# A change to a kernel

A Trainium2 kernel in raw Bass. Each change is traced through the code before it is run; then its result is given, and at the end why.

## The inputs

From the reference program:

~~~python
D_MODEL = 1024
BATCH = 1
SEQ = 1024
DEPTH = 1
DEC_BATCH = 8
DEC_SEQ = 16
PAST_LEN = 512
CHUNK = 64
Q_BLOCK = 128
N_HEADS = 8
QK_NOPE = 64
QK_ROPE = 32
V_HEAD = 64
Q_LORA = 256
KV_LORA = 128
ROPE_THETA = 10000.0
MLA_SCALE = (QK_NOPE + QK_ROPE) ** -0.5
CONV_WIDTH = 512
CONV_K = 3
MIX_WIDTH = N_HEADS * V_HEAD + CONV_WIDTH
IN_WIDTH = Q_LORA + KV_LORA + QK_ROPE + 3 * CONV_WIDTH
SPLITS = [Q_LORA, Q_LORA + KV_LORA, Q_LORA + KV_LORA + QK_ROPE,
          Q_LORA + KV_LORA + QK_ROPE + CONV_WIDTH, Q_LORA + KV_LORA + QK_ROPE + 2 * CONV_WIDTH]
N_MEM = 256
X_HEADS = 4
X_HEAD_DIM = D_MODEL // X_HEADS
X_SCALE = X_HEAD_DIM ** -0.5
N_GROUPS = 4
EXPERTS_PER_GROUP = 8
N_EXPERTS = N_GROUPS * EXPERTS_PER_GROUP
TOP_K = 2
D_EXPERT = 512
MOE_BLOCK = 128
ALPHA = (2 * DEPTH) ** 0.25
BETA = (8 * DEPTH) ** -0.25
LN_EPS = 1e-5
RMS_EPS = 1e-6
kernel_name = "hybrid_mla_shortconv_hiermoe_stream_step"
~~~

The reference program's inputs, by name, type and shape:

~~~text
x_prompt: float32 [1, 1024, 1024]
x_sample: float32 [8, 16, 1024]
cache_kv_latent: float32 [1, 8, 512, 128]
cache_k_rope: float32 [1, 8, 512, 32]
cache_conv: float32 [1, 8, 2, 512]
cache_mem_k: float32 [1, 8, 256, 4, 256]
cache_mem_v: float32 [1, 8, 256, 4, 256]
mem_prompt: float32 [1, 256, 1024]
w_in: float32 [1, 1024, 1952]
q_norm_g: float32 [1, 256]
kv_norm_g: float32 [1, 128]
w_uq: float32 [1, 256, 768]
w_ukv: float32 [1, 128, 1024]
conv_w: float32 [1, 3, 512]
w_out: float32 [1, 1024, 1024]
ln1_g: float32 [1, 1024]
ln1_b: float32 [1, 1024]
w_xq: float32 [1, 1024, 1024]
w_xk: float32 [1, 1024, 1024]
w_xv: float32 [1, 1024, 1024]
w_xo: float32 [1, 1024, 1024]
ln2_g: float32 [1, 1024]
ln2_b: float32 [1, 1024]
w_router_group: float32 [1, 1024, 4]
b_router_group: float32 [1, 4]
w_router_expert: float32 [1, 1024, 32]
b_router_expert: float32 [1, 4, 8]
w_exp_gate: float32 [1, 32, 1024, 512]
w_exp_up: float32 [1, 32, 1024, 512]
w_exp_down: float32 [1, 32, 512, 1024]
ln3_g: float32 [1, 1024]
ln3_b: float32 [1, 1024]
~~~

## The kernel

This version passes the check below. Parts that the changes do not touch are left out, as marked.

~~~python
import concourse.bass as bass
from concourse import mybir
from contextlib import ExitStack, contextmanager
def consts_table():
    import numpy as np
    p = np.arange(128)
    ident = np.eye(128, dtype=np.float32)
    tri = (p[:, None] < p[None, :]).astype(np.float32)
    ones = np.ones((128, 128), np.float32)
    half = 16
    inv = (np.float32(10000.0) ** (-np.arange(half, dtype=np.float32) / np.float32(half))).astype(np.float32)
    rope = np.zeros((128, 9, 64), np.float32)
# ... lines 13 to 21 left out
class Count:
    def __init__(self, name):
        self.name, self.fixed, self.local, self.turn = name, 0, 0, None
    def next(self, by=1):
        self.local += by
        return by
    def value(self):
        own = self.fixed + self.local
        return own if self.turn is None else own + self.turn[0] * self.turn[1]
# ... lines 31 to 36 left out
def encoder_layer_kernel(nc, A, O):
    f32, f32r, i32, u32 = mybir.dt.float32, mybir.dt.float32r, mybir.dt.int32, mybir.dt.uint32
    ALU, ACT, AX = mybir.AluOpType, mybir.ActivationFunctionType, mybir.AxisListType
    ds = bass.ds
    P, D, NT, PT = 128, 1024, 9, 8
    NB, ROWS, PAST = 8, 16, 512
    H, DN, DR, DV = 8, 64, 32, 64
    HW = DN + DR
    QL, KL, CW = 256, 128, 512
    INW = QL + KL + DR + 3 * CW
    XH, XD, MEM = 4, 256, 256
# ... lines 48 to 50 left out
    MLA_SCALE, X_SCALE = float(HW) ** -0.5, float(XD) ** -0.5
# ... lines 52 to 54 left out
    FAR = -1e30
# ... lines 56 to 73 left out
    def by_rows(name):
        return A[name].rearrange("l (k p) n -> p (l k) n", p=P)
# ... lines 76 to 89 left out
    with ctx:
        def sb(name, shape, dt=f32):
            return ctx.enter_context(nc.sbuf_tensor(name, shape, dt))[tuple(slice(None) for _ in shape)]
        def sem(name):
            return ctx.enter_context(nc.semaphore(name))
        tables = sb("tables", [P, 3 * P + NT * 64 + P + 2 * NT])
        ident, tri, ones = (tables[:, i * P:(i + 1) * P] for i in range(3))
# ... lines 97 to 127 left out
        ARENA, ROUNDED = 47872, 30720
# ... lines 129 to 132 left out
        LOWS, LAST_LOW = 39168 + 2 * D, 7 * 2 * INW + INW
        x_low = []
# ... lines 135 to 139 left out
        rounded = sb("rounded", [P, ROUNDED], f32r)
        beside = sb("beside", [P, ARENA - ROUNDED])
        mixTs = beside[:, 46336 - ROUNDED:46336 - ROUNDED + 4 * P].rearrange("p (k c) -> p k c", k=4)
        def area(at, *dims):
            n = 1
            for d in dims:
                n *= d
            assert at + n <= ARENA, (at, dims)
            got, names = arena[:, at:at + n], "abc"[:len(dims)]
            if len(dims) == 1:
                return got
            return got.rearrange(f"p ({' '.join(names)}) -> p {' '.join(names)}",
                                 **{c: d for c, d in zip(names, dims)})
        def pair(at, *dims):
            n = 1
# ... lines 155 to 168 stand in the diff
        mem, memT, memk = area(37120, 2, D), area(39168, 2, KT, P), area(41216, 2, D)
        memv_first, memkT_first = area(39168, 2, D), area(37120, KT, MEM)
        w_xk, w_xv = area(15616, KT, D), area(23808, KT, D)
        def high(c):
            return rounded[:, c * 2 * D:c * 2 * D + D]
        def low(c):
            return rounded[:, c * 2 * D + D:(c + 1) * 2 * D]
        w_in_high = [rounded[:, k * 2 * INW:k * 2 * INW + INW] for k in range(KT)]
        w_in_low = [rounded[:, k * 2 * INW + INW:(k + 1) * 2 * INW] for k in range(KT - 1)] + [w_in_last]
# ... lines 178 to 197 stand in the diff
        wq_raw = [(ring[k % 6], *((0, 112) if k < 6 else (k - 5, 32))) for k in range(KT)]
        wo_raw = [(ring[k % 4], *((3, 80) if k < 4 else (k - 4, (128, 48, 48, 96)[k - 4]))) for k in range(KT)]
        rows_hi, rows_lo = ([rounded[:, 20480 + u * 2048 + half * D:20480 + u * 2048 + half * D + D] for u in (0, 1)] for half in (0, 1))
        x1T = rounded[:, 20480:24576].rearrange("p (u s k c) -> p s k u c", u=2, s=2, k=KT)
        gain1, shift1 = area(KEEP, D), area(KEEP + D, D)
        xr, res = pair(VAL, D), pair(VAL + 2048, D)
        cv0, cv1 = area(VAL + 8192, 4, CW), area(39168, 4, CW)
# ... lines 205 to 228 left out
        at = [36864]
# ... lines 230 to 243 left out
        at[0] = 47360
# ... lines 245 to 257 left out
        gain3, shift3 = area(WA + 9 * D, D), area(WA + 10 * D, D)
        yk = [area(WA + (11 + 2 * t) * D, 2, D) for t in range(NT)]
# ... lines 260 to 263 left out
        T = [ctx.enter_context(nc.psum_tensor(f"T{u}", [P, 1024], f32)) for u in (0, 1)]
# ... lines 265 to 275 stand in the diff
        sumsq_ready, rrms_ready, gates_ready = (sem(n) for n in ("sumsq_ready", "rrms_ready", "gates_ready"))
# ... lines 277 to 279 left out
        gb_out, lat_out, u_out, q_out = ([sem(f"{n}{u}") for u in (0, 1)] for n in ("gb_out", "lat_out", "u_out", "q_out"))
# ... lines 281 to 286 stand in the diff
        sq_in, sq_ps, sq_ready, wukT_ready = (sem(n) for n in ("sq_in", "sq_ps", "sq_ready", "wukT_ready"))
# ... lines 288 to 335 left out
        def _(sp):
            for u in (0, 1):
                sp.sem_inc(gb_out[u], 16)
                sp.sem_inc(lat_out[u], 32)
                sp.sem_inc(u_out[u], 16)
                sp.sem_inc(q_out[u], 16)
            sp.dma_start(ident, A["tables"][:, 0:P]).then_inc(mem_in, 16)
# ... lines 343 to 349 stand in the diff
            load_w_in(0)
            load_w_in(1)
            sp.dma_start(tables[:, P:], A["tables"][:, P:]).then_inc(consts_in, 16)
# ... lines 353 to 355 left out
            for dst, src in ((q_gain, A["q_norm_g"]), (kv_gain, A["kv_norm_g"]), (b_router[:, 0:NG], A["b_router_group"]),
                             (b_router[:, NG:], A["b_router_expert"].rearrange("l g e -> l (g e)"))):
                sp.dma_start(dst, src.to_broadcast([P, dst.shape[1]])).then_inc(consts_in, 16)
            sp.dma_start(w_router[:, :, 0:NG], by_rows("w_router_group")).then_inc(consts_in, 16)
            sp.dma_start(w_router[:, :, NG:], by_rows("w_router_expert")).then_inc(consts_in, 16)
# ... lines 361 to 364 left out
            sp.dma_start(mem_k_out, memk).then_inc(mem_out, 16)
# ... lines 366 to 371 stand in the diff
            sp.dma_start(memkT_dram, memkT_first.rearrange("p k c -> p (k c)")).then_inc(mem_out, 16)
            sp.wait_ge(mem_ps, 8)
# ... lines 374 to 380 stand in the diff
                for t, u, n in tiles:
                    sp.wait_ge(gates_ready, t + 1)
                    sp.dma_start(gb_dram[ds(t * P, P), :], gbs[u]).then_inc(gb_out[u], 16)
                for t, u, n in tiles:
                    sp.wait_ge(norm_done, t + 1)
                    sp.dma_start(tokens(lat_p, lat_s, t), ckvn[u]).then_inc(lat_out[u], 16)
                    sp.dma_start(tokens(kr_p, kr_s, t), krpad[u][:, DN:]).then_inc(lat_out[u], 16)
                for t, u, n in tiles:
                    sp.wait_ge(u_ready, t + 1)
                    if isinstance(t, int) and t == PT:
                        for b in range(NB):
                            sp.dma_start(us_dram[b, 2:, :], us[u][b * ROWS:(b + 1) * ROWS, :]).then_inc(edge_out, 16)
                        sp.sem_inc(u_out[u], 16)
                    else:
                        sp.dma_start(u_dram[ds(t * P + 2, P), :], us[u]).then_inc(u_out[u], 16)
                for t, u, n in tiles:
                    sp.wait_ge(q_turned, t + 1)
                    sp.dma_start(q_dram[ds(t * P, P), :], qrow[u]).then_inc(q_out[u], 16)
            with sp.Fori(0, 3) as j:
                for t, u, n in two(j):
                    sp.wait_ge(xT_ps, t + 1)
                    sp.dma_start(x_a[u], x_p[ds((t + 2) * P, P), :]).then_inc(x_in[u], 16)
                store_rows(two(j))
            sp.wait_ge(xT_ps, 7)
# ... lines 405 to 418 stand in the diff
                sp.wait_ge(lat_out[u], 32 + 32 * uses)
                sp.wait_ge(u_out[u], 16 + 16 * uses)
                sp.wait_ge(gb_out[u], 16 + 16 * uses)
            sp.wait_ge(conv_ps, NT)
# ... lines 423 to 431 stand in the diff
                sp.dma_start(w_out_raw[k], w_out_rows[:, k, :]).then_inc(win_lo_in, 16)
            sp.dma_start(q_s, q_dram[PT * P:, :].rearrange("p (h c) -> p h c", h=H)).then_inc(sq_in, 16)
            sp.dma_start(lat_all, cache_lat).then_inc(cache_in[0], 16)
            sp.dma_start(lat_new[0:ROWS, :, :], lat_s.rearrange("(b r) c -> r b c", r=ROWS)).then_inc(sq_in, 16)
            sp.wait_ge(edge_out, 16 * (2 + NB))
            sp.dma_start(conv_p, u_dram[PT * P:PT * P + 2, :]).then_inc(edge_out, 16)
# ... lines 438 to 444 stand in the diff
                w = (t + 1) % 2
# ... lines 446 to 466 left out
            for dst, name in ((gain1, "ln1_g"), (shift1, "ln1_b")):
                sp.dma_start(dst, A[name].to_broadcast([P, D])).then_inc(ln_in, 16)
# ... lines 469 to 491 left out
            sp.dma_start(gain2, A["ln2_g"].to_broadcast([P, D])).then_inc(ln_in, 16)
# ... lines 493 to 542 left out
            def load_down(e):
                sp.dma_start(w_raw[2], w_down[ds(e, 1), :, :, :].rearrange("e p k n -> p (e k n)")).then_inc(raw_in[2], 16)
# ... lines 545 to 566 left out
            sp.dma_start(gain3, A["ln3_g"].to_broadcast([P, D])).then_inc(ln_in, 16)
            sp.dma_start(shift3, A["ln3_b"].to_broadcast([P, D])).then_inc(ln_in, 16)
# ... lines 569 to 577 left out
            sp.wait_ge(edge_out, 16 * (4 + NB))
# ... lines 579 to 583 left out
        def _(pe):
            pe.sem_inc(ctx_ps, 2)
# ... lines 586 to 602 left out
            for k in range(KT):
                if k % 2 == 0:
                    pe.wait_ge(ring_in[k // 2], 16)
                for c in (0, 1):
# ... lines 607 to 613 stand in the diff
                transposes(out, memk[:, c, :], KT).then_inc(mem_ps, 1)
# ... lines 615 to 620 left out
            pe.wait_ge(mem_dve, 3)
# ... lines 622 to 628 stand in the diff
                    if u == 1:
                        pe.wait_ge(mem_act, 4)
                    for x, parts in ((x_high[u], (w_in_high, w_in_low)), (x_low[u], (w_in_high,))):
                        if x is x_low[u]:
# ... lines 633 to 641 left out
                for t, u, n in tiles:
# ... lines 643 to 649 left out
                    got.then_inc(conv_ps, 1)
                for t, u, n in tiles:
# ... lines 652 to 654 left out
                    nc.tensor.transpose(M[u][0:HW, 3 * P:4 * P], krpad[u], ident).then_inc(cT_ps, 1)
                for t, u, n in tiles:
                    pe.wait_ge(cqT_ready, t + 1)
                    pe.wait_ge(u_ready, t + 1)
                    for dst, c in ((M[u][:, 512:896], 0), (T[u][:, 0:384], 384)):
                        for k in (0, 1):
                            got = nc.tensor.matmul(dst, cqT[u][:, k, :], w_uq[:, k, c:c + 384], start=(k == 0), stop=(k == 1))
# ... lines 662 to 665 left out
            project(two(PT // 2 - 1))
# ... lines 667 to 677 stand in the diff
                dst = (T[0], M[0])[half]
                for i in range(4):
# ... lines 680 to 700 stand in the diff
                i = ORDER[n]
                pe.wait_ge(pT_ready, g + 2)
                pe.wait_ge(o_done, g + 1)
                o = M[1][:, (n % 2) * 512:(n % 2) * 512 + DV]
# ... lines 705 to 720 stand in the diff
                h, n = divmod(g, PT)
                pe.wait_ge(exp_done, g + 3)
# ... lines 723 to 734 stand in the diff
                    turn_queries(h + 1, 1)
# ... lines 736 to 740 left out
            for h in range(H):
                got = nc.tensor.transpose(M[0][0:HW, h * P:(h + 1) * P], q_s[:, h, :], ident)
            got.then_inc(sq_ps, 1)
            for h in range(H):
                got = nc.tensor.transpose(T[0][0:DN, h * P:(h + 1) * P], w_ukv[:, h, 0:DN], ident)
            got.then_inc(sq_ps, 1)
            pe.wait_ge(sq_ready, 1)
            pe.wait_ge(wukT_ready, 1)
# ... lines 749 to 755 stand in the diff
                for c in range(4):
                    nc.tensor.transpose(T[1][:, c * P:(c + 1) * P], lat_all[:, b, c * P:(c + 1) * P], ident)
                for c in range(4):
                    at = (4 * b + c) * DR
                    got = nc.tensor.transpose(T[1][0:HW, 512 + c * P:512 + (c + 1) * P], kr_all[:, at:at + HW], ident)
                got.then_inc(latb_ps, 1)
            def cache_scores(b):
# ... lines 763 to 769 left out
                nc.tensor.matmul(M[u][:, 0:PAST], q_rope, krTb[u][0:HW, :], start=False, stop=True).then_inc(sb_ps, 1)
            def turn_probs_of(b):
# ... lines 772 to 775 left out
                nc.tensor.transpose(T[0][0:ROWS, 512:512 + P], p_b[b % 2][:, PAST:], ident).then_inc(pTb_ps, 1)
            def weigh_cache(b):
# ... lines 778 to 781 left out
                nc.tensor.matmul(M[u][:, 0:P], lat_new[0:ROWS, b, :], pT_b[u][0:ROWS, 4, :], start=False, stop=True).then_inc(ctx_ps, 1)
# ... lines 783 to 799 left out
            pe.wait_ge(ctx_done, 2 + NB)
# ... lines 801 to 1147 left out
        def _(act):
            act.sem_inc(q_rows, 2)
            act.sem_inc(exp_done, 2)
# ... lines 1151 to 1172 left out
            def project(tiles):
# ... lines 1174 to 1180 left out
                for t, u, n in tiles:
                    act.wait_ge(conv_ps, t + 1)
                    act.wait_ge(u_out[u], 16 * n + 16)
                    nc.scalar.copy(us[u], T[u][:, 512:1024]).then_inc(gates_ready, 1)
                for t, u, n in tiles:
                    act.wait_ge(cT_ps, t + 1)
                    nc.scalar.copy(cqT[u].rearrange("p k c -> p (k c)"), M[u][:, 0:2 * P]).then_inc(cqT_ready, 1)
# ... lines 1188 to 1196 stand in the diff
                    nc.scalar.copy(qrow[u][:, 0:384], M[u][:, 512:896])
# ... lines 1198 to 1205 left out
            for u, uses in ((0, 5), (1, 4)):
                act.wait_ge(q_out[u], 16 + 16 * uses)
                act.wait_ge(lat_out[u], 32 + 32 * uses)
                act.wait_ge(u_out[u], 16 + 16 * uses)
# ... lines 1210 to 1229 stand in the diff
            act.wait_ge(sq_ps, 1)
            nc.scalar.mul(qTs[0:HW], M[0][0:HW, :].rearrange("p (h b r) -> p b h r", h=H, b=NB), MLA_SCALE).then_inc(sq_ready, 1)
            def turn_cache(b):
# ... lines 1233 to 1237 left out
                nc.scalar.copy(krTb[u][DN:HW, :], T[1][DN:HW, 512:1024]).then_inc(latb_ready, 1)
            def probs_turned(b):
                act.wait_ge(pTb_ps, b + 1)
                nc.scalar.copy(pT_b[b % 2][:, 0:4, :].rearrange("p c q -> p (c q)"), T[0][:, 0:512])
                nc.scalar.copy(pT_b[b % 2][0:ROWS, 4, :], T[0][0:ROWS, 512:512 + P]).then_inc(pTb_ready, 1)
            turn_cache(0)
            act.wait_ge(sq_ps, 3)
            nc.scalar.copy(qabs, M[1][:, :].rearrange("p (h b r) -> p b h r", h=H, b=NB)).then_inc(sq_ready, 1)
            turn_cache(1)
            act.wait_ge(win_lo_in, 16 + 16 * KT)
# ... lines 1248 to 1261 left out
            for t in range(NT):
# ... lines 1263 to 1268 left out
                if t == 5:
                    act.wait_ge(conv_ready, PT - 1)
                    for b in range(NB):
                        for k in range(3):
                            nc.scalar.dma_start(cv1[b * ROWS:(b + 1) * ROWS, k, :], us_dram[b, k:k + ROWS, :]).then_inc(conv_in[1], 16)
# ... lines 1274 to 1290 left out
            def queries(j, heads):
                for h in heads:
                    act.wait_ge(qT_ps, 2 * H + 4 * j + h + 1)
                    nc.scalar.mul(qxT_p[:, 2 * h:2 * h + 2, :].rearrange("p c q -> p (c q)"), T[h // 2][:, (h % 2) * 512:(h % 2 + 1) * 512],
                                  X_SCALE).then_inc(qT_ready, 1)
# ... lines 1296 to 1474 left out
        def _(dve):
            step = Count("dve")
            dve.sem_inc(o_done, 2)
            dve.sem_inc(pT_ready, 1)
            dve.sem_inc(ctx_done, 2)
            dve.sem_inc(logits_done, 2)
            def take_low(out, x, highs):
                return nc.vector.tensor_tensor(out, x, highs.bitcast(f32), ALU.subtract)
            def split_w_in(chunks):
                for k in chunks:
                    dve.wait_ge(w_high, k + 1)
                    take_low(w_in_low[k], w_in_raw[k % 3][0], w_in_high[k]).then_inc(w_low, 1)
            def turn_x(tiles):
                for t, u, n in tiles:
                    dve.wait_ge(xT_ready, t + 1)
                    take_low(x_low[u], T[u][:, :], x_high[u]).then_inc(xT_low, 1)
# ... lines 1491 to 1499 left out
            dve.wait_ge(mem_out, 16)
# ... lines 1501 to 1507 stand in the diff
                msin = rope[:, ds(t, 1), DR:DR + half].to_broadcast([P, heads, half])
                sin = rope[:, ds(t, 1), DR + half:].to_broadcast([P, heads, half])
                a, b = rot
                nc.vector.tensor_tensor(a, x, cos, ALU.mult)
                nc.vector.tensor_tensor(b[:, :, 0:half], x[:, :, half:], msin, ALU.mult)
                nc.vector.tensor_tensor(b[:, :, half:], x[:, :, 0:half], sin, ALU.mult).then_inc(dve_step, step.next())
                dve.wait_ge(dve_step, step.value())
                return a, b
            def project(tiles):
                for t, u, n in tiles:
                    dve.wait_ge(rrms_ready, t + 1)
# ... lines 1519 to 1522 left out
                    nc.vector.tensor_tensor(krpad[u][:, DN:].rearrange("p (h c) -> p h c", h=1), a, b, ALU.add).then_inc(norm_done, 1)
                for t, u, n in tiles:
# ... lines 1525 to 1530 stand in the diff
                    nc.vector.tensor_tensor(x, a, b, ALU.add).then_inc(q_turned, 1)
            with dve.Fori(0, PT // 2 - 1) as j, step.loop(j, 4, PT // 2 - 1):
                project(two(j))
                turn_x(two(j + 1))
# ... lines 1535 to 1548 stand in the diff
                s = g % 2
# ... lines 1550 to 1557 stand in the diff
                h, n = divmod(g, PT)
                s, i = n % 2, ORDER[n]
                dve.wait_ge(pT_ps, g + 1)
                nc.vector.tensor_copy(prT[s][:, 0:i + 1, :].rearrange("p i c -> p (i c)"), M[0][:, 0:(i + 1) * P]).then_inc(pT_ready, 1)
# ... lines 1562 to 1573 stand in the diff
            dve.wait_ge(sq_ps, 2)
            nc.vector.tensor_copy(wukT[0:DN, :, :].rearrange("p h c -> p (h c)"), T[0][0:DN, :]).then_inc(wukT_ready, 1)
            dve.wait_ge(sq_ready, 2)
            def cache_context(b):
                dve.wait_ge(ctx_ps, b + 3)
                nc.vector.tensor_copy(ctxT[:, :, b * ROWS:(b + 1) * ROWS], M[b % 2][:, 0:P].rearrange("p (h r) -> p h r", h=H)).then_inc(ctx_done, 1)
            for b in range(NB):
                u = b % 2
                dve.wait_ge(sb_ps, b + 1)
                nc.vector.tensor_reduce(negmax[u][:, 0:1], M[u][:, 0:PAST + ROWS], AX.X, ALU.max, negate=True).then_inc(sb_negmax, 1)
                dve.wait_ge(sb_exp, b + 1)
                nc.vector.reciprocal(rinv[u][:, 0:1], rsum[u][:, 0:1]).then_inc(dve_step, step.next())
                dve.wait_ge(dve_step, step.value())
                nc.vector.tensor_scalar(p_b[u], p_b[u], rinv[u][:, 0:1], None, ALU.mult).then_inc(sb_p, 1)
# ... lines 1588 to 1590 left out
                take_low(low(b), w_out_raw[b], high(b)).then_inc(w_low, 1)
            cache_context(NB - 1)
            dve.wait_ge(consts_in, 16 * 11)
            def add_rows(n, u, x, r):
# ... lines 1595 to 1597 left out
                nc.vector.bn_stats(stats[u][:, 6:12], r[u][:, 512:]).then_inc(dve_step, step.next())
                dve.wait_ge(dve_step, step.value())
                dve.sem_inc(waited, 1)
                nc.vector.bn_aggr(moments[u][:, :], stats[u][:, :]).then_inc(var_ready, 1)
            def norm_rows(n, u, x, r, gain, shift):
                dve.wait_ge(var_ready, n + 1)
                nc.vector.scalar_tensor_tensor(r[u], r[u], moments[u][:, 0:1], gain, ALU.subtract, ALU.mult).then_inc(dve_step, step.next())
                dve.wait_ge(dve_step, step.value())
                dve.wait_ge(rstd_ready, n + 1)
                return nc.vector.scalar_tensor_tensor(x[u], r[u], rstd[u][:, 0:1], shift, ALU.mult, ALU.add)
            def mix_low(t):
                u = t % 2
                dve.wait_ge(rows_high, t + 1)
                if t < PT:
                    take_low(rows_lo[u], T[u][:, :], rows_hi[u]).then_inc(rows_low, 1)
                else:
                    take_low(rows_lo[u][:, 0:512], mixTs.rearrange("p k c -> p (k c)"), rows_hi[u][:, 0:512])
                    take_low(rows_lo[u][:, 512:], T[u][:, 512:], rows_hi[u][:, 512:]).then_inc(rows_low, 1)
# ... lines 1616 to 1628 left out
            def turn_x1(t, n):
                dve.wait_ge(rows_high, NT + n + 1)
                take_low(x1T[:, 1, :, t % 2, :], T[t % 2 if t > 1 else 1 - t][:, :].rearrange("p (k c) -> p k c", k=KT), x1T[:, 0, :, t % 2, :]).then_inc(rows_low, 1)
            for k in range(KT):
                dve.wait_ge(w_high, 2 * KT + k + 1)
                take_low(low(k), wq_raw[k][0], high(k)).then_inc(w_low, 1)
# ... lines 1635 to 1883 left out
            def centre_gain(p):
                u, t = p % 2, SEQ[p]
                then(nc.vector.tensor_scalar(meanof[u], moments[u][:, 0:1], -1.0 / D, None, ALU.mult))
                nc.vector.scalar_tensor_tensor(yk[t][:, 1, :], xl[t], meanof[u], M[0][:, :], ALU.add, ALU.mult).then_inc(dve_step, step.next())
# ... lines 1888 to 1904 left out
            dve.wait_ge(dve_step, step.value())
# ... lines 1906 to 1910 left out
        def _(pool):
            step = Count("pool")
            nc.gpsimd.memset(minus_half[:, :], -0.5)
# ... lines 1914 to 1921 stand in the diff
                pool.wait_ge(pool_step, step.value())
                return nc.gpsimd.tensor_tensor(out, x, minus_half[:, 0:x.shape[1]], ALU.pow)
            def latents(tiles):
                for t, u, n in tiles:
                    pool.wait_ge(sumsq_ready, t + 1)
                    inverse_root(rrms[u][:, :], sumsq[u][:, :], RMS_EPS).then_inc(rrms_ready, 1)
# ... lines 1928 to 1939 stand in the diff
                cv = (cv0, cv1)[w]
                pool.wait_ge(conv_in[w], 64 * (t // 2 + 1) if t < PT else 64 * 4 + 16 * (3 * NB + 1))
# ... lines 1942 to 1946 left out
                got.then_inc(pool_step, step.next())
                pool.wait_ge(pool_step, step.value())
                nc.gpsimd.tensor_tensor(out, cv[:, 0, :], cv[:, 1, :], ALU.add).then_inc(pool_step, step.next())
                pool.wait_ge(pool_step, step.value())
                nc.gpsimd.tensor_tensor(out, out, cv[:, 2, :], ALU.add).then_inc(pool_step, step.next())
                pool.wait_ge(pool_step, step.value())
# ... lines 1953 to 1963 left out
            def out_low(t):
                pool.wait_ge(rows_high, 2 * NT + t + 1)
                nc.gpsimd.tensor_tensor(rows_lo[t % 2], oT[:, t, :, :].rearrange("p k c -> p (k c)"), rows_hi[t % 2].bitcast(f32),
                                        ALU.subtract).then_inc(o_low, 1)
# ... lines 1968 to 1980 left out
            def gather(column, u):
                pool.sem_inc(waited, 1)
# ... lines 1983 to 1985 left out
            def scatter(b, column, u):
                pool.wait_ge(ye_rows, b + 1)
                pool.sem_inc(waited, 1)
# ... lines 1989 to 2034 left out
def kernel(**inputs):
# ... lines 2036 to 2046 left out
    ins["tables"] = nc.dram_tensor("in_tables", arrays["in_tables"].shape, _mybir.dt.float32, kind="ExternalInput").ap()
# ... lines 2048 to 2052 left out
~~~

## The check

Each version is built for the chip and then run in the instruction-level simulator with its race detector on. The run must end, and the outputs must be finite and agree with the reference within bounds. A version can fail by a data race, a semaphore race, a deadlock, NaN or inf, wrong values, a read of memory that it has not written, or a refusal by the build. The simulator fills memory that was never written with NaN and refuses most reads of bytes that still belong to an earlier tile.

## Change 1, to the kernel above

~~~diff
--- before.py
+++ after.py
@@ -155,14 +155,21 @@
             for d in dims:
                 n *= d
             return [area(at + u * n, *dims) for u in (0, 1)]
+        def aside(at, *dims):
+            n = 1
+            for d in dims:
+                n *= d
+            got, names = beside[:, at - ROUNDED:at - ROUNDED + n], "abc"[:len(dims)]
+            return got if len(dims) == 1 else got.rearrange(f"p ({' '.join(names)}) -> p {' '.join(names)}",
+                                                            **{c: d for c, d in zip(names, dims)})
         WA, KEEP = 0, 3 * KT * D
         memkT = area(KEEP + 2304, KT, MEM)
         memv = area(KEEP + 4352, 2, D)
         ATT = KEEP + 6400
         attn = area(KEEP + 2304, PT, H * DV)
-        w_ukv = area(31232, H, DN + DV)
-        latT = area(32256, NT * P)
-        krTs = area(33408, P)
+        w_ukv = aside(31232, H, DN + DV)
+        latT = aside(32256, NT * P)
+        krTs = aside(33408, P)
         VAL = ATT + 4096
         value = area(VAL, PT, H * DV)
         WORK = VAL + 4096
@@ -178,20 +185,24 @@
         w_in_raw = [(beside[:, at - ROUNDED:at - ROUNDED + INW], slot) for at, slot in ((43648, 0), (45600, 1), (32000, 2))]
         assert LOWS == WORK + 2 * D
         w_uq, x_a, qrow, cqT = area(33536, 2, H * HW), pair(35072, D), pair(37120, H * HW), pair(38656, 2, P)
-        kT, gbs, us = pair(WORK, D), pair(40192, CW), pair(46720, CW)
+        krT, gbs, us = aside(WORK, D), pair(40192, CW), pair(46720, CW)
         q_gain, kv_gain = area(43264, QL), area(43264 + QL, KL)
         rot_q = [(area(o, H, DR), area(o + H * DR, H, DR)) for o in (43648, 44160)]
         cqn, ckvn, krpad, sq_junk = pair(44672, QL), pair(45184, KL), pair(45440, HW), area(45632, QL)
         rot_k = [(area(o, 1, DR), area(o + DR, 1, DR)) for o in (45888, 45952)]
-        qh, wk = pair(WA + 16384, PT, HW), pair(WA + 17920, DN)
-        q_first, wk_first = area(LOWS + D, PT, HW), area(LOWS + D + PT * HW, DN)
-        qT, pr, prT = pair(WORK + 2048, D), pair(WORK + 4096, D), pair(WORK + 6144, PT, P)
+        qh, q_first = pair(WA + 16384, PT, HW), area(LOWS + D, PT, HW)
+        pr, prT = pair(WORK + 4096, D), pair(WORK + 6144, PT, P)
+        kT_hi, kT_lo, qT_hi, qT_lo = ([rounded[:, at + u * D:at + (u + 1) * D] for u in (0, 1)] for at in (0, 2 * D, 4 * D, 6 * D))
+        SEEN = HW + PT
+        latT_hi, latT_lo = (rounded[:, at:at + PT * P] for at in (KEEP, KEEP + D))
+        wv_hi, wv_lo = (rounded[:, at:at + H * DV] for at in (KEEP + 2304, KEEP + 2304 + H * DV))
+        wk_hi, wk_lo = (x_low[0][:, at:at + H * DN] for at in (0, H * DN))
         kr_all = area(WA + 16384, DN + NB * 4 * DR)
         lat_all, lat_new = area(WA + 18048, NB, 4 * KL), area(WA + 22144, NB, KL)
         q_s, pT_b = area(WA + 23168, H, HW), pair(WA + 23168, 5, P)
-        wukT, ctxT = area(VAL, H, P), area(VAL + 2048, H, P)
-        qabs, qTs = area(VAL + 1024, NB, H, ROWS), area(VAL + 3072, NB, H, ROWS)
-        latTb, krTb, p_b = pair(32256, PAST), pair(41216, PAST), [area(at, PAST + ROWS) for at in (WA + 17472, 42240)]
+        wukT, ctxT = aside(VAL, H, P), aside(VAL + 2048, H, P)
+        qabs, qTs = aside(VAL + 1024, NB, H, ROWS), aside(VAL + 3072, NB, H, ROWS)
+        latTb, krTb, p_b = [aside(32256 + u * PAST, PAST) for u in (0, 1)], [aside(41216 + u * PAST, PAST) for u in (0, 1)], [area(at, PAST + ROWS) for at in (WA + 17472, 42240)]
         w_out_raw = [below[:, 8192 + k * D:8192 + (k + 1) * D] for k in range(KT)]
         ring = [below[:, at:at + D] for at in (16384, 17408, 18432, 19456)]
         ring += [beside[:, at - ROUNDED:at - ROUNDED + D] for at in (41216, 42240)]
@@ -265,11 +276,11 @@
         M = [ctx.enter_context(nc.psum_tensor(f"M{u}", [P, 1024], f32)) for u in (0, 1)]
         gate_ps = [M[0][:, 0:512], T[1][:, 512:1024]]
         consts_in, mem_in = sem("consts_in"), sem("mem_in")
-        wxv_in, win_lo_in, win_hi_in = sem("wxv_in"), sem("win_lo_in"), sem("win_hi_in")
+        win_lo_in, win_hi_in = sem("win_lo_in"), sem("win_hi_in")
         mem_ps, mem_act, mem_dve, mem_out = sem("mem_ps"), sem("mem_act"), sem("mem_dve"), sem("mem_out")
         dve_step, pool_step = sem("dve_step"), sem("pool_step")
         waited = sem("waited")
-        pads_zero = sem("pads_zero")
+        pads_ready = sem("pads_ready")
         x_in = [sem(f"x_in{u}") for u in (0, 1)]
         xT_ps, xT_ready = sem("xT_ps"), sem("xT_ready")
         latent_ps, conv_ps = sem("latent_ps"), sem("conv_ps")
@@ -281,6 +292,7 @@
         edge_out = sem("edge_out")
         value_ps, value_ready = sem("value_ps"), sem("value_ready")
         head_in = [sem(f"head_in{u}") for u in (0, 1)]
+        att_high = sem("att_high")
         qT_ps, kT_ps, qT_ready, kT_ready = (sem(n) for n in ("qT_ps", "kT_ps", "qT_ready", "kT_ready"))
         s_ps, negmax_ready, exp_done, pT_ps, pT_ready, o_ps, o_done = (
             sem(n) for n in ("s_ps", "negmax_ready", "exp_done", "pT_ps", "pT_ready", "o_ps", "o_done"))
@@ -343,7 +355,7 @@
             sp.dma_start(mem, mem_rows).then_inc(mem_in, 16)
             for q in range(4):
                 sp.dma_start(w_xk[:, 2 * q:2 * q + 2, :], by_rows("w_xk")[:, 2 * q:2 * q + 2, :]).then_inc(ring_in[q], 16)
-            sp.dma_start(w_xv, by_rows("w_xv")).then_inc(wxv_in, 16)
+            sp.dma_start(w_xv, by_rows("w_xv")).then_inc(win_hi_in, 16)
             def load_w_in(k):
                 raw, slot = w_in_raw[k % 3]
                 sp.dma_start(raw, w_in_rows[:, k, :]).then_inc(raw_in[slot], 16)
@@ -366,6 +378,7 @@
             sp.wait_ge(w_low, 5)
             load_w_in(7)
             sp.wait_ge(w_low, 6)
+            sp.wait_ge(win_hi_in, 16)
             sp.dma_start(w_uq, by_rows("w_uq")).then_inc(win_hi_in, 16)
             sp.wait_ge(mem_out, 16)
             sp.wait_ge(mem_dve, 4)
@@ -374,7 +387,7 @@
             sp.dma_start(w_ukv, A["w_ukv"].rearrange("l p (h c) -> p (l h) c", h=H)).then_inc(win_lo_in, 16)
             sp.wait_ge(mem_act, 4)
             sp.dma_start(mem_v_out, memv_first).then_inc(mem_out, 16)
-            sp.wait_ge(pads_zero, 1)
+            sp.wait_ge(pads_ready, 1)
             sp.dma_start(u_dram[0:2, :], zero_row).then_inc(edge_out, 16)
             sp.dma_start(us_dram[:, 0:2, :], cache_conv).then_inc(edge_out, 16)
             def store_rows(tiles):
@@ -405,14 +418,12 @@
             sp.dma_start(x_a[0], x_s).then_inc(x_in[0], 16)
             store_rows(two(3))
             q_heads = q_dram[0:PT * P, :].rearrange("(i p) c -> p i c", p=P)
-            w_ukv_cols = A["w_ukv"].rearrange("l p c -> (l p) c")
-            def load_head(h, q, w):
+            def load_head(h, q):
                 sp.dma_start(q, q_heads[:, :, h * HW:(h + 1) * HW]).then_inc(head_in[h % 2], 16)
-                sp.dma_start(w, w_ukv_cols[:, h * (DN + DV):h * (DN + DV) + DN]).then_inc(head_in[h % 2], 16)
             for u in (0, 1):
                 sp.wait_ge(q_out[u], 16 + 16 * 4)
             sp.wait_ge(conv_ps, PT)
-            load_head(0, q_first, wk_first)
+            load_head(0, q_first)
             store_rows(LAST_TILE)
             for u, uses in ((0, 5), (1, 4)):
                 sp.wait_ge(q_out[u], 16 + 16 * uses)
@@ -423,9 +434,9 @@
             sp.dma_start(shift2, A["ln2_b"].to_broadcast([P, D])).then_inc(consts_in, 16)
             for k in range(3):
                 sp.dma_start(conv_w[:, k, :], A["conv_w"][0, k:k + 1, :].to_broadcast([P, CW])).then_inc(consts_in, 16)
-            load_head(1, qh[1], wk[1])
-            sp.wait_ge(head_in[0], 32)
-            load_head(2, qh[0], wk[0])
+            load_head(1, qh[1])
+            sp.wait_ge(head_in[0], 16)
+            load_head(2, qh[0])
             sp.wait_ge(win_lo_in, 16)
             w_out_rows, w_xq_rows, w_xo_rows = by_rows("w_out"), by_rows("w_xq"), by_rows("w_xo")
             for k in range(KT):
@@ -438,7 +449,7 @@
             sp.dma_start(conv_s, us_dram[:, ROWS:, :]).then_inc(edge_out, 16)
             for h in range(3, H):
                 sp.wait_ge(kT_ps, 2 * (h - 2) + 2)
-                load_head(h, qh[h % 2], wk[h % 2])
+                load_head(h, qh[h % 2])
             sp.wait_ge(kT_ps, 2 * H)
             sp.dma_start(kr_all[:, DN:].rearrange("p (b c) -> p b c", b=NB), cache_kr).then_inc(cache_in[1], 16)
             def load_conv(t):
@@ -607,7 +618,7 @@
                     for c0, c1 in BOTH:
                         got = nc.tensor.matmul(M[c][:, c0:c1], memT[:, c, k, :], w_xk[:, k, c0:c1], start=(k == 0), stop=(k == KT - 1))
             got.then_inc(mem_ps, 2)
-            pe.wait_ge(wxv_in, 16)
+            pe.wait_ge(win_hi_in, 16)
             product(T[0], memT[:, 0, :, :], w_xv, BOTH).then_inc(mem_ps, 1)
             pe.wait_ge(mem_dve, 2)
             for c, out in ((0, T[1]), (1, M[0])):
@@ -622,7 +633,7 @@
             turn_x(two(0))
             product(M[1], memT[:, 1, :, :], w_xv, BOTH).then_inc(mem_ps, 1)
             pe.wait_ge(mem_dve, 4)
-            pe.wait_ge(win_hi_in, 16)
+            pe.wait_ge(win_hi_in, 32)
             def project(tiles):
                 for t, u, n in tiles:
                     pe.wait_ge(xT_ready, t + 1)
@@ -667,11 +678,14 @@
             turn_x(LAST_TILE)
             project(LAST_TILE)
             pe.wait_ge(q_rows, 2 + NT)
-            pe.wait_ge(win_lo_in, 16)
+            pe.wait_ge(att_high, 2)
+            pe.wait_ge(kT_ready, 2)
             for c, dst in enumerate((T[0], T[1], M[0], M[1])):
                 for i in (0, 1):
-                    got = nc.tensor.matmul(dst[:, i * 512:(i + 1) * 512], latT[:, (2 * c + i) * P:(2 * c + i + 1) * P],
-                                           w_ukv[:, :, DN:], start=True, stop=True)
+                    tile = slice((2 * c + i) * P, (2 * c + i + 1) * P)
+                    nc.tensor.matmul(dst[:, i * 512:(i + 1) * 512], latT_hi[:, tile], wv_hi, start=True, stop=False)
+                    nc.tensor.matmul(dst[:, i * 512:(i + 1) * 512], latT_hi[:, tile], wv_lo, start=False, stop=False)
+                    got = nc.tensor.matmul(dst[:, i * 512:(i + 1) * 512], latT_lo[:, tile], wv_hi, start=False, stop=True)
                 got.then_inc(value_ps, 1)
             def turn_queries(h, half):
                 q = qh[h % 2] if h else q_first
@@ -680,21 +694,26 @@
                     got = nc.tensor.transpose(dst[0:HW, 512 + i * P:512 + (i + 1) * P], q[:, 4 * half + i, :], ident)
                 got.then_inc(qT_ps, 1)
             def keys(h, c):
-                nc.tensor.matmul(T[1][0:DN, 512:], wk[h % 2] if h else wk_first, latT[:, c * 512:(c + 1) * 512], start=True, stop=True).then_inc(kT_ps, 1)
+                out, head, rows = T[1][0:DN, 512:], slice(h * DN, (h + 1) * DN), slice(c * 512, (c + 1) * 512)
+                nc.tensor.matmul(out, wk_hi[:, head], latT_hi[:, rows], start=True, stop=False)
+                nc.tensor.matmul(out, wk_hi[:, head], latT_lo[:, rows], start=False, stop=False)
+                nc.tensor.matmul(out, wk_lo[:, head], latT_hi[:, rows], start=False, stop=True).then_inc(kT_ps, 1)
             def scores(g):
                 h, n = divmod(g, PT)
                 u, i = h % 2, ORDER[n]
                 pe.wait_ge(exp_done, g + 1)
                 if n == 0:
                     pe.wait_ge(qT_ready, 2 * h + 1)
-                    pe.wait_ge(kT_ready, 2 * h + 1)
+                    pe.wait_ge(kT_ready, 4 + 2 * h + 1)
                 if n == 1:
                     pe.wait_ge(qT_ready, 2 * h + 2)
-                    pe.wait_ge(kT_ready, 2 * h + 2)
+                    pe.wait_ge(kT_ready, 4 + 2 * h + 2)
+                q = slice(i * P, (i + 1) * P)
                 for c in range(0, (i + 1) * P, 512):
                     c1 = min(c + 512, (i + 1) * P)
-                    got = nc.tensor.matmul(T[n % 2][:, c:c1], qT[u][0:HW, i * P:(i + 1) * P], kT[u][0:HW, c:c1],
-                                           start=True, stop=True)
+                    nc.tensor.matmul(T[n % 2][:, c:c1], qT_hi[u][0:SEEN, q], kT_hi[u][0:SEEN, c:c1], start=True, stop=False)
+                    nc.tensor.matmul(T[n % 2][:, c:c1], qT_hi[u][0:HW, q], kT_lo[u][0:HW, c:c1], start=False, stop=False)
+                    got = nc.tensor.matmul(T[n % 2][:, c:c1], qT_lo[u][0:HW, q], kT_hi[u][0:HW, c:c1], start=False, stop=True)
                 got.then_inc(s_ps, 1)
             def weigh_values(g):
                 h, n = divmod(g, PT)
@@ -705,16 +724,21 @@
                 for c in range(i + 1):
                     got = nc.tensor.matmul(o, prT[n % 2][:, c, :], value[:, c, h * DV:(h + 1) * DV], start=(c == 0), stop=(c == i))
                 got.then_inc(o_ps, 1)
-            pe.wait_ge(head_in[0], 32)
+            pe.wait_ge(head_in[0], 16)
             pe.wait_ge(value_ready, 1)
             turn_queries(0, 0)
+            pe.wait_ge(att_high, 3)
+            pe.wait_ge(kT_ready, 3)
             pe.wait_ge(value_ready, 2)
             keys(0, 0)
             pe.wait_ge(value_ready, 3)
             turn_queries(0, 1)
-            pe.wait_ge(kT_ready, 1)
+            pe.wait_ge(kT_ready, 4 + 1)
             keys(0, 1)
             pe.wait_ge(value_ready, 4)
+            pe.wait_ge(att_high, 4)
+            pe.wait_ge(kT_ready, 4)
+            pe.wait_ge(pads_ready, 3)
             scores(0)
             scores(1)
             for g in range(PT * H):
@@ -723,12 +747,12 @@
                 pe.wait_ge(pT_ready, g + 1)
                 transposes(M[0], pr[n % 2], ORDER[n] + 1).then_inc(pT_ps, 1)
                 if n == 6 and h + 1 < H:
-                    pe.wait_ge(kT_ready, 2 * (h + 1) + 1)
+                    pe.wait_ge(kT_ready, 4 + 2 * (h + 1) + 1)
                     keys(h + 1, 1)
                 if g + 2 < PT * H:
                     scores(g + 2)
                 if n == 4 and h + 1 < H:
-                    pe.wait_ge(head_in[(h + 1) % 2], 32 * ((h + 1) // 2) + 32)
+                    pe.wait_ge(head_in[(h + 1) % 2], 16 * ((h + 1) // 2) + 16)
                     keys(h + 1, 0)
                 if n == 5 and h + 1 < H:
                     turn_queries(h + 1, 0)
@@ -749,7 +773,7 @@
             pe.wait_ge(o_done, 2 + PT * H)
             pe.wait_ge(cache_in[0], 16)
             pe.wait_ge(cache_in[1], 16)
-            pe.wait_ge(pads_zero, 2)
+            pe.wait_ge(pads_ready, 4)
             def turn_cache(b):
                 if b > 0:
                     pe.wait_ge(latb_ready, b)
@@ -1188,9 +1212,15 @@
                     if isinstance(t, int) and t == PT:
                         nc.scalar.copy(latT[:, PT * P:], M[u][:, 2 * P:3 * P])
                         nc.scalar.copy(krTs[0:HW, :], M[u][0:HW, 3 * P:4 * P])
+                        act.wait_ge(conv_ps, NT)
+                        nc.scalar.copy(latT_hi, latT[:, 0:PT * P]).then_inc(att_high, 1)
+                        act.wait_ge(win_lo_in, 16)
+                        nc.scalar.copy(wv_hi.rearrange("p (h c) -> p h c", h=H), w_ukv[:, :, DN:]).then_inc(att_high, 1)
+                        nc.scalar.copy(wk_hi.rearrange("p (h c) -> p h c", h=H), w_ukv[:, :, 0:DN]).then_inc(att_high, 1)
+                        nc.scalar.copy(kT_hi[0][DN:HW, :], krT[DN:HW, :]).then_inc(att_high, 1)
                     else:
                         nc.scalar.copy(latT[:, ds(t * P, P)], M[u][:, 2 * P:3 * P])
-                        nc.scalar.copy(kT[0][DN:HW, ds(t * P, P)], M[u][DN:HW, 3 * P:4 * P])
+                        nc.scalar.copy(krT[DN:HW, ds(t * P, P)], M[u][DN:HW, 3 * P:4 * P])
                 for t, u, n in tiles:
                     act.wait_ge(q_ps, t + 1)
                     act.wait_ge(q_out[u], 16 * n + 16)
@@ -1210,20 +1240,29 @@
                 act.wait_ge(gb_out[u], 16 + 16 * uses)
             act.wait_ge(edge_out, 16 * (2 + NB))
             act.wait_ge(q_rows, 2 + NT)
-            nc.scalar.copy(kT[1][DN:HW, :], kT[0][DN:HW, :])
             for c, src in enumerate((T[0], T[1], M[0], M[1])):
                 act.wait_ge(value_ps, c + 1)
                 nc.scalar.copy(value[:, 2 * c:2 * c + 2, :].rearrange("p i c -> p (i c)"), src[:, :]).then_inc(value_ready, 1)
             def queries_scaled(h):
                 for half, src in enumerate((T[0], M[0])):
                     act.wait_ge(qT_ps, 2 * h + half + 1)
-                    nc.scalar.mul(qT[h % 2][0:HW, half * 512:half * 512 + 512], src[0:HW, 512:], MLA_SCALE).then_inc(qT_ready, 1)
+                    nc.scalar.mul(qT_hi[h % 2][0:HW, half * 512:half * 512 + 512], src[0:HW, 512:], MLA_SCALE).then_inc(att_high, 1)
+            def keys_high(h, c):
+                act.wait_ge(kT_ps, 2 * h + c + 1)
+                nc.scalar.copy(kT_hi[h % 2][0:DN, c * 512:(c + 1) * 512], T[1][0:DN, 512:]).then_inc(att_high, 1)
+            act.wait_ge(qT_ps, 1)
+            keys_high(0, 0)
             queries_scaled(0)
+            keys_high(0, 1)
             for g in range(PT * H):
                 h, n = divmod(g, PT)
                 w = (ORDER[n] + 1) * P
+                if n == 6 and h + 1 < H:
+                    keys_high(h + 1, 0)
                 if n == 7 and h + 1 < H:
                     queries_scaled(h + 1)
+                if n == 0 and h > 0:
+                    keys_high(h, 1)
                 act.wait_ge(negmax_ready, g + 1)
                 nc.scalar.activation(pr[n % 2][:, 0:w], T[n % 2][:, 0:w], ACT.Exp, bias=negmax[n % 2][:, 0:1],
                                      scale=1.0, accum_out=rsum[n % 2][:, 0:1]).then_inc(exp_done, 1)
@@ -1501,7 +1540,7 @@
             turn_x(two(0))
             split_w_in(range(5, KT))
             dve.wait_ge(consts_in, 16 * 7)
-            dve.wait_ge(pads_zero, 1)
+            dve.wait_ge(pads_ready, 1)
             def turn_rows(t, x, heads, rot):
                 half = DR // 2
                 cos = rope[:, ds(t, 1), 0:DR].to_broadcast([P, heads, DR])
@@ -1525,6 +1564,12 @@
                     dve.wait_ge(gates_ready, t + 1)
                     nc.vector.tensor_tensor(us[u], T[u][:, 0:CW], us[u], ALU.mult).then_inc(u_ready, 1)
                 for t, u, n in tiles:
+                    if isinstance(t, int) and t == PT:
+                        dve.wait_ge(att_high, 1)
+                        take_low(latT_lo, latT[:, 0:PT * P], latT_hi).then_inc(kT_ready, 1)
+                        dve.wait_ge(att_high, 2)
+                        take_low(wv_lo.rearrange("p (h c) -> p h c", h=H), w_ukv[:, :, DN:], wv_hi.rearrange("p (h c) -> p h c", h=H)).then_inc(kT_ready, 1)
+                for t, u, n in tiles:
                     dve.wait_ge(q_rows, t + 3)
                     x = qrow[u].rearrange("p (h c) -> p h c", h=H)[:, :, DN:]
                     a, b = turn_rows(t, x, H, rot_q[u])
@@ -1535,14 +1580,23 @@
             project(two(PT // 2 - 1))
             turn_x(LAST_TILE)
             project(LAST_TILE)
-            def keys_out(h, c):
-                dve.wait_ge(kT_ps, 2 * h + c + 1)
-                nc.vector.tensor_copy(kT[h % 2][0:DN, c * 512:(c + 1) * 512], T[1][0:DN, 512:]).then_inc(kT_ready, 1)
+            dve.wait_ge(att_high, 3)
+            take_low(wk_lo.rearrange("p (h c) -> p h c", h=H), w_ukv[:, :, 0:DN], wk_hi.rearrange("p (h c) -> p h c", h=H)).then_inc(kT_ready, 1)
+            dve.wait_ge(att_high, 4)
+            take_low(kT_lo[0][DN:HW, :], krT[DN:HW, :], kT_hi[0][DN:HW, :]).then_inc(kT_ready, 1)
+            def keys_low(h, c):
+                dve.wait_ge(att_high, 4 + 4 * h + 3 * c + 1)
+                cols = slice(c * 512, (c + 1) * 512)
+                take_low(kT_lo[h % 2][0:DN, cols], T[1][0:DN, 512:], kT_hi[h % 2][0:DN, cols]).then_inc(kT_ready, 1)
+            def queries_low(h):
+                for half, src in enumerate((T[0], M[0])):
+                    dve.wait_ge(att_high, 4 + 4 * h + half + 2)
+                    cols = slice(half * 512, (half + 1) * 512)
+                    nc.vector.scalar_tensor_tensor(qT_lo[h % 2][0:HW, cols], src[0:HW, 512:], MLA_SCALE, qT_hi[h % 2][0:HW, cols].bitcast(f32),
+                                                   ALU.mult, ALU.subtract).then_inc(qT_ready, 1)
             def row_max(g):
                 s, w = g % 2, (ORDER[g % PT] + 1) * P
                 dve.wait_ge(s_ps, g + 1)
-                nc.vector.memset(T[s][0:64, w - 64:w], FAR).then_inc(dve_step, step.next())
-                dve.wait_ge(dve_step, step.value())
                 nc.vector.tensor_reduce(negmax[s][:, 0:1], T[s][:, 0:w], AX.X, ALU.max, negate=True).then_inc(negmax_ready, 1)
             def scale_rows(g):
                 h, n = divmod(g, PT)
@@ -1550,8 +1604,9 @@
                 dve.wait_ge(o_ps, g + 1)
                 nc.vector.tensor_scalar(attn[:, ORDER[n], h * DV:(h + 1) * DV], M[1][:, s * 512:s * 512 + DV], rinv[s][:, 0:1],
                                         None, ALU.mult).then_inc(o_done, 1)
-            keys_out(0, 0)
-            keys_out(0, 1)
+            keys_low(0, 0)
+            queries_low(0)
+            keys_low(0, 1)
             row_max(0)
             row_max(1)
             for g in range(PT * H):
@@ -1562,12 +1617,14 @@
                 dve.wait_ge(o_done, g + 1)
                 nc.vector.reciprocal(rinv[s][:, 0:1], rsum[s][:, 0:1]).then_inc(dve_step, step.next())
                 if n == 6 and h + 1 < H:
-                    keys_out(h + 1, 1)
+                    queries_low(h + 1)
+                    keys_low(h + 1, 1)
                 if g + 2 < PT * H:
                     row_max(g + 2)
                 if n == 4 and h + 1 < H:
-                    keys_out(h + 1, 0)
+                    keys_low(h + 1, 0)
                 if g > 0:
+                    dve.wait_ge(dve_step, step.value() - 1)
                     scale_rows(g - 1)
             dve.wait_ge(dve_step, step.value())
             scale_rows(PT * H - 1)
@@ -1914,8 +1971,8 @@
             nc.gpsimd.memset(zero_row[:, :], 0.0)
             pool.wait_ge(w_low, KT)
             nc.gpsimd.memset(krpad[0][:, 0:DN], 0.0)
-            nc.gpsimd.memset(krpad[1][:, 0:DN], 0.0).then_inc(pads_zero, 1)
-            pool.wait_ge(pads_zero, 1)
+            nc.gpsimd.memset(krpad[1][:, 0:DN], 0.0).then_inc(pads_ready, 1)
+            pool.wait_ge(pads_ready, 1)
             def inverse_root(out, x, eps):
                 pool.sem_inc(waited, 1)
                 nc.gpsimd.tensor_scalar(x, x, eps, None, ALU.add).then_inc(pool_step, step.next())
@@ -1928,12 +1985,27 @@
             with pool.Fori(0, PT // 2) as j, step.loop(j, 2, PT // 2):
                 latents(two(j))
             latents(LAST_TILE)
+            pool.wait_ge(conv_ps, NT)
+            pool.wait_ge(rrms_ready, NT)
+            own = ident[HW:SEEN, HW:SEEN].unsqueeze(2).to_broadcast([PT, PT, 64])
+            for u in (0, 1):
+                q_side, k_side = (x[u][HW:SEEN, :].rearrange("p (t s c) -> p t s c", t=PT, s=2) for x in (qT_hi, kT_hi))
+                for side, half, far in ((q_side, 0, 1.0), (k_side, 1, FAR)):
+                    nc.gpsimd.memset(side[:, :, 1 - half, :].bitcast(f32), 0.0).then_inc(pool_step, step.next())
+                    pool.wait_ge(pool_step, step.value())
+                    nc.gpsimd.tensor_scalar(side[:, :, half, :], own, far, None, ALU.mult).then_inc(pool_step, step.next())
+                    pool.wait_ge(pool_step, step.value())
+            pool.sem_inc(pads_ready, 1)
+            pool.wait_ge(att_high, 4)
+            nc.gpsimd.tensor_copy(kT_hi[1][DN:HW, :], krT[DN:HW, :]).then_inc(pool_step, step.next())
+            pool.wait_ge(pool_step, step.value())
+            nc.gpsimd.tensor_tensor(kT_lo[1][DN:HW, :], krT[DN:HW, :], kT_hi[1][DN:HW, :].bitcast(f32), ALU.subtract).then_inc(pads_ready, 1)
             pool.wait_ge(kT_ps, 2 * H)
             pool.wait_ge(o_done, 2 + PT * H)
             nc.gpsimd.memset(kr_all[:, 0:DN], 0.0)
             for u in (0, 1):
                 got = nc.gpsimd.memset(krTb[u][0:DN, :], 0.0)
-            got.then_inc(pads_zero, 1)
+            got.then_inc(pads_ready, 1)
             pool.wait_ge(consts_in, 16 * 11)
             def convolve(t):
                 w = (t + 1) % 2
~~~

### Trace

1. The hunks, in order:
   - Layout: `aside` gives f32 views in `beside`. `w_ukv`, `latT`, `krTs`, `wukT`, `ctxT`, `qabs`, `qTs`, `latTb`, `krTb` move to it at unchanged offsets. `krT` replaces `kT`. New f32r views are `kT_hi/lo`, `qT_hi/lo`, `latT_hi/lo`, `wv_hi/lo`, and `wk_hi/lo` in `x_low[0]`.
   - Semaphores: `wxv_in` folds into `win_hi_in`; `pads_zero` becomes `pads_ready`; `att_high` is new.
   - SP: `load_head` loads only q, so `head_in` counts 16 per head.
   - PE: values, keys and scores become three matmuls each; scores use SEEN = 104 rows in the first.
   - ACT: writes the high parts. DVE: writes the low parts, loses the FAR memset and gains a `step.value() - 1` wait.
   - Pool: writes mask rows 96..103 and the second buffer's rope rows.

2. Space. Does a new view cover live data? INW is 1952, so w_in fills `rounded` from 0 to 29280. kT_hi is 0..2048, kT_lo 2048..4096, qT_hi 4096..6144, qT_lo 6144..8192; `w_out_raw` starts at 8192. latT_hi/lo are 24576..26624, wv_hi/lo 26880..27904. All lie on w_in. ACT's first write follows `act.wait_ge(conv_ps, NT)`, Pool's follows `pool.wait_ge(conv_ps, NT)`, and DVE's follow `att_high`. The weights are dead by then.

3. `attn` is 26880..30976 and covers wv. Its first write waits `o_ps` 1, from a PE matmul after all value matmuls, so this closes. latT_hi/lo share bytes with `gain1`/`shift1`, whose load comes after SP's `sp.wait_ge(kT_ps, 2 * H)`. `krTb` at 41216 covers the likely place of `x_low[0]`; its Pool memset also waits `kT_ps` 2H. The lines allocating `x_low` are left out.

4. `win_hi_in`: w_xv brings 16, and SP waits 16 before issuing w_uq, which brings 32. PE waits 16 and then 32. Two DMAs are never in flight on it, so partial increments cannot mix. `head_in[0]` gets head 0, then SP waits 16 before head 2. Head 4's load waits `kT_ps` 6, behind PE's own wait for head 2.

5. ACT reads its own `latT`. Is tile 7's copy complete? It precedes tile 6's qrow copy in ACT order. PE's reuse of T[0] for tile 8 should wait on that `q_rows`; the wait is in left-out lines, but the initial `act.sem_inc(q_rows, 2)` fits `t + 1`, and ACT then waits `conv_ps` 9, behind that. The chain also covers krT. Tile 8's own latT columns, 1024..1151, are not in `latT[:, 0:PT * P]`.

6. `att_high`: setup gives latT 1, wv 2, wk 3, rope rows 4. Head 0: keys 5, queries 6 and 7, keys 8. DVE waits 4+1, 4+2, 4+3, 4+3+1. Head h is 4+4h further, in ACT order n=6 (keys 0), n=7 (queries), n=0 of the next head (keys 1). For h=3 the values are 17, 18, 19, 20, matching. `kT_ready` is 4 from setup, then two per head: scores wait 5 and 6 for head 0, 19 and 20 for head 7.

7. Mask. `side` splits 1024 columns as 8 x 2 x 64. Row 96+t of q is 1 on the first half of tile t; row 96+t of k is FAR on its second half. The product adds FAR exactly for rows 0..63 against the last 64 columns of the diagonal tile, the range the removed memset covered. All other entries are 0. Both halves are written for both buffers, and `own` is an 8 x 8 identity block starting at the same partition 96. PE's first read waits `pads_ready` 3: the krpad memset, the `sem_inc` after all Pool waits, and the final subtract.

8. Are the rope rows 64..95 of the second buffer written? Pool copies krT to kT_hi[1] after `att_high` 4, waits its step, then subtracts into kT_lo[1]. The first buffer comes from ACT and DVE at `att_high` 4 and `kT_ready` 4, which PE waits. The low matmuls read 0:HW only, so unwritten rows 96..103 of the low buffers are never read.

9. Deadlock at the handover between heads, with G = 8h. DVE at G+4 does row_max(G+6), then waits for ACT's `keys_high(h+1, 0)` before exp(G+6). ACT needs exp(G+5), whose row_max ran at DVE G+3. PE issues the keys at G+4 after scores(G+6), needing exp(G+4). That moves.
   DVE at G+6 waits ACT's queries at G+7, after exp(G+6), and the turns. Line numbers place `turn_queries(h + 1, 1)` directly under `n == 5`, beside half 0, so both are available. DVE then waits `keys_high(h+1, 1)`, which ACT does at G+8 before exp(G+8); ACT needs exp(G+7), maxed at DVE G+5. PE issued keys(h+1,1) at G+6 after `kT_ready` from DVE G+4. No cycle.

10. PSUM life. Old waits let scores n=0 use half 0 only, so ORDER[0] is at most 3, a bound the new waits share. T[1] columns 512: hold the keys until `kT_ready`, which PE waits before the second half's keys and before scores n=1. T[0] 512: holds queries until `qT_ready`, waited before the next head's scores. M[0] 512: is read by DVE at G+6; PE's G+8 transposes wait exp(G+8), whose max comes later on DVE. ACT always reads first and DVE waits for it, so those two do not share a bank at once.

11. qh reuse: load_head(3) waits `kT_ps` 4. Keys(1,1) runs at n=6, after both turns of head 1 at n=5. The kr_all load (16384..17472) similarly waits `kT_ps` 16.

12. Removed memset and its wait. One step per iteration remains, so `step.value() - 1` names reciprocal(g-1), exactly what scale_rows(g-1) reads; the Trainium skill warns that a DVE statistic used as the next op's scalar needs such a wait. rinv's overwrite is kept behind `o_done` g+1, that is scale_rows(g-2). rsum's overwrite by exp(g+2) follows row_max(g+2), which is behind reciprocal(g) on the strict FIFO.

13. Legality: the outputs are f32r from ACT, DVE and Pool, and existing `out_low` has Pool write f32r. Pool touches only SBUF; its zero memset goes through an f32 bitcast, and the Trainium skill does not say how the builder views this. `scalar_tensor_tensor` has one PSUM input. Each score product is at most 512 columns, and the groups open with `start=True` and close in order in one bank.

14. Precision: high*high + high*low + low*high drops only low*low; q's low part is src*scale - high, consistent with the high part.

15. No fault was found. The riskiest accesses are the first scores reading mask rows 96..103, closed by `pe.wait_ge(pads_ready, 3)`, and DVE's query reads at n=6, closed by `att_high`. Remaining risk is in the left-out allocation lines and the f32 memset into f32r bytes. The forecast is a pass.

Verdict before the run: it passes the check (chance of passing: 80 in 100).

### Result

The version passed the check. It also gave the right result on a Trainium2 chip.

## Why change 1 passed

A near version failed with a data race:

~~~text
RaceCondition: Single-core race (core 0)
READ(rinv0) without proper synchronization with prior op WRITE(rinv0) which is DVE instruction #132, but this READ is only synchronized with DVE instructions through #131.
Prior Instruction I-12164 : DVE Reciprocal wait:S[o_done]>=1 out=[dt.float32@rinv0_set:[[1, 128], [1, 1]]] in=[dt.float32@rsum0_set:[[1, 128], [1, 1]]]  update:S[dve_step]++1
[cut]
~~~

From that version to this one:

~~~diff
--- before.py
+++ after.py
@@ -1625,4 +1625,5 @@
                     keys_low(h + 1, 0)
                 if g > 0:
+                    dve.wait_ge(dve_step, step.value() - 1)
                     scale_rows(g - 1)
             dve.wait_ge(dve_step, step.value())
~~~

The place most easily broken is `rinv` in DVE's attention loop. `scale_rows(g - 1)` takes `rinv[s][:, 0:1]` as a pointer scalar, written by the reciprocal of the trip before. The old `row_max` held a FAR memset that counted a step and a `dve.wait_ge(dve_step, step.value())`. That wait, meant for the memset, also covered the reciprocals. The change moves the mask into the score product and removes both.

The near version lacks `dve.wait_ge(dve_step, step.value() - 1)`. Its message names a Reciprocal with `wait:S[o_done]>=1`, so g = 0, writing `rinv0`. The unprotected read is likely `scale_rows(0)` at g = 1. There `o_done` >= 2 is met by the initial `dve.sem_inc(o_done, 2)` and proves nothing. From g = 2 on, `o_done` >= g + 1 needs `scale_rows(g - 2)`, issued after reciprocal(g - 1), so the in-order queue would cover the read; no run isolates this.

In the passing version each trip counts one step, so the value less one names exactly reciprocal(g - 1). The rule comes from the message and from the Trainium skill (the VectorE perf modes page): the drain between DVE ops does not protect a `[P,1]` result used as the next op's scalar, and a semaphore does.

The trace in hindsight. The forecast was right. Step 12 decided it: it found the removed wait, counted one step per trip and named reciprocal(g-1) as the value the scale reads. Step 5 rested on left-out PE waits for the reuse of `T[0]`. Step 10 inferred the first entry of `ORDER`, which is not printed, and did not treat the transposes at G+6 and G+7 into `M[0]`, which stay off the waiting queries only if those entries of `ORDER` are at most 3. Step 13 left the f32 memset into f32r bytes open; the build and simulator pass settle that the checker accepts it, and the chip run gave the right result. Step 15 did not rank the `rinv` read among the riskiest.

To carry over. When an instruction is removed together with its same-engine wait, list every earlier write that the wait also covered, and check the first trips, where a semaphore's initial increments can satisfy the remaining waits.
